# A change to a kernel

A Trainium2 kernel in Tile for eight cores. Each change is traced through the code before it is run; then its result is given, and at the end why.

## The inputs

From the reference program:

~~~python
D_MODEL = 1024
BATCH = 1
SEQ = 1024
DEPTH = 1
GRID_W = 64
MIX_WIDTH = D_MODEL
NA_HEADS = 8
NA_HEAD_DIM = 64
NA_WIDTH = NA_HEADS * NA_HEAD_DIM
NA_WIN_R = 8
NA_WIN_C = 16
NA_QCB = 16
NA_KCB = 32
NA_NCB = GRID_W // NA_QCB
HG_HEADS = 4
HG_DK = 128
HG_DV = 128
HG_FDIM = HG_HEADS * HG_DK
HG_WIDTH = HG_HEADS * HG_DV
HG_CHUNK = 64
D_FF = 4 * D_MODEL
RMS_EPS = 1e-6
SPLIT_SIZES = (NA_WIDTH, NA_WIDTH, NA_WIDTH, HG_FDIM, HG_FDIM, HG_FDIM, HG_WIDTH, HG_WIDTH)
D_IN_PROJ = 3 * NA_WIDTH + 3 * HG_FDIM + 2 * HG_WIDTH
kernel_name = "hybrid_natten_hgrn2_encoder_block"
_drawn_inputs = setup_float32
def setup_float32(seed: int = 0) -> dict:
    key = jax.random.key(0)
    ks = jax.random.split(key, 14)
    f32 = jnp.float32
    nrm = lambda k, shape, s: jax.random.normal(k, shape, f32) * s
    return {
        "x": jax.random.normal(ks[0], (BATCH, SEQ, D_MODEL), f32),
        "w_in": nrm(ks[1], (DEPTH, D_MODEL, D_IN_PROJ), D_MODEL ** -0.5),
        "w_out": nrm(ks[2], (DEPTH, MIX_WIDTH, D_MODEL), MIX_WIDTH ** -0.5),
        "attn_norm_w": 1.0 + nrm(ks[3], (DEPTH, D_MODEL), 0.02),
        "mlp_norm_w": 1.0 + nrm(ks[4], (DEPTH, D_MODEL), 0.02),
        "q_norm_w": 1.0 + nrm(ks[5], (DEPTH, NA_HEAD_DIM), 0.02),
        "k_norm_w": 1.0 + nrm(ks[6], (DEPTH, NA_HEAD_DIM), 0.02),
        "rpb": nrm(ks[7], (DEPTH, NA_HEADS, 2 * NA_WIN_R - 1, 2 * NA_WIN_C - 1), 0.02),
        "hg_norm_w": 1.0 + nrm(ks[8], (DEPTH, HG_DV), 0.02),
        "lb_fwd": 1.0 + nrm(ks[9], (DEPTH + 1, HG_FDIM), 0.1),
        "lb_bwd": 1.0 + nrm(ks[10], (DEPTH + 1, HG_FDIM), 0.1),
        "w_up": nrm(ks[11], (DEPTH, D_MODEL, D_FF), D_MODEL ** -0.5),
        "w_down": nrm(ks[12], (DEPTH, D_FF, D_MODEL), D_FF ** -0.5),
    }
def setup_float32(seed=0):
    import zlib
    import numpy as np
    out = dict(_drawn_inputs(seed))
    spreads = {}
    factors = {'attn_norm_w': 3.204,
     'mlp_norm_w': 10.432,
     'q_norm_w': 8.0,
     'k_norm_w': 8.0,
     'rpb': 64.0,
     'hg_norm_w': 6.439}
    for name, (base, spread) in spreads.items():
        noise = np.random.default_rng([zlib.crc32(name.encode()), seed]).standard_normal(out[name].shape)
        drawn = base * np.exp(spread * noise) if base else spread * noise
        out[name] = __import__('jax').numpy.asarray(drawn.astype(out[name].dtype))
    for name, factor in factors.items():
        out[name] = (out[name] * factor).astype(out[name].dtype)
    return out
def setup_inputs():
    return {k: jnp.asarray(v).astype(jnp.bfloat16) for k, v in setup_float32(0).items()}
~~~

## The kernel

This version passes the check below. Lines that stand in the diff are not repeated here, as marked.

~~~python
import numpy as np
import concourse.bass as bass
from concourse import mybir
F32 = mybir.dt.float32
BF = mybir.dt.bfloat16
U8 = mybir.dt.uint8
ALU = mybir.AluOpType
ACT = mybir.ActivationFunctionType
AX = mybir.AxisListType
NEG = -1.0e9
def input_shard_spec():
    return {}
def _bf16(a):
    import ml_dtypes
    return np.ascontiguousarray(a).astype(ml_dtypes.bfloat16)
def _tables():
    full = np.zeros((2, 128, 896), np.float32)
    inter = np.zeros((2, 128, 640), np.float32)
    for o in range(2):
        for qr in range(2):
            for qc in range(64):
                qcol = 63 - qc if o else qc
                st = min(max(qcol - 8, 0), 48)
                for kc in range(64):
                    kcol = 63 - kc if o else kc
                    bad = not (st <= kcol < st + 16)
                    for j in range(14):
                        if bad:
                            full[o, qr * 64 + qc, j * 64 + kc] = NEG
                    for j in range(10):
                        dr = j - 4 - qr
                        ok = (-4 <= dr <= 3) if o == 0 else (-3 <= dr <= 4)
                        if bad or not ok:
                            inter[o, qr * 64 + qc, j * 64 + kc] = NEG
    eye = np.eye(128, dtype=np.float32)
    perm = np.stack([eye, eye[::-1]])
    return full, inter, perm
def _level_masks():
    m = np.zeros((6, 128, 32), np.uint8)
    for p in range(128):
        j = p % 32
        m[0, p, j] = 1
        for n, s in enumerate((1, 2, 4, 8, 16)):
            for i in range(32):
                if i // (2 * s) == j // (2 * s) and i // s == j // s + 1:
                    m[n + 1, p, i] = 1
    return np.ascontiguousarray(m.transpose(1, 0, 2))
def kernel(tc, ins, outs):
    nc = tc.nc
    V, S, G, T = nc.vector, nc.scalar, nc.gpsimd, nc.tensor
# ... lines 51 to 143 stand in the diff
        deps = ([bulk[-2]] if len(bulk) > 1 else []) + ([after] if after is not None else [])
# ... lines 145 to 188 stand in the diff
        if flip[0] % 2:
# ... lines 190 to 221 stand in the diff
    V.tensor_copy(out=rp2[:], in_=pr1[:])
    pr2 = pa(F32, [15, 31])
# ... lines 224 to 249 stand in the diff
    fch = [ph.tile([128, 512], F32, name=f"fch{i}") for i in range(2)]
    ktok = ph.tile([128, 8, 128], BF, name="ktok")
    def hg_levels(hf):
        q, k = qt[hf], kt[hf]
        V.memset(adg[hf][:], 0.0)
        pd = pw([128, 6, 128])
        pf = pa()
        def small(n, qq):
            for c in range(4):
                for r in range(4):
                    lo = c * 128 + r * 32
                    T.matmul(
                        pd[r * 32 : r * 32 + 32, n, c * 32 : c * 32 + 32],
                        k[:, lo : lo + 32],
                        qq[:, lo : lo + 32],
                        start=True,
                        stop=True,
                        tile_position=(0, r * 32),
                    )
            V.copy_predicated(
                out=adg[hf][:],
                mask=lvl[:, n, :].unsqueeze(1).broadcast_to([128, 4, 32]),
                data=pd[:, n, :].rearrange("p (c i) -> p c i", i=32),
            )
        small(0, q0[hf])
        fcur = f1[hf][:]
        foff = 0
        for n, s in enumerate((1, 2, 4, 8, 16, 32, 64)):
            if s <= 16:
                small(n + 1, q)
            elif s == 32:
                for c in range(4):
                    for r in (0, 64):
                        lo = c * 128 + r
                        T.matmul(pf[r : r + 32, lo + 32 : lo + 64], k[:, lo : lo + 32], q[:, lo + 32 : lo + 64], start=True, stop=True, tile_position=(0, r))
            else:
                for c in range(4):
                    lo = c * 128
                    T.matmul(pf[0:64, lo + 64 : lo + 128], k[:, lo : lo + 64], q[:, lo + 64 : lo + 128], start=True, stop=True, tile_position=(0, 0))
            nb = 512 // (2 * s)
            fv = fcur.rearrange("p (n t) -> p n t", t=2)
            qv = q[:].rearrange("p (n t s) -> p n t s", t=2, s=s)
            kv = k[:].rearrange("p (n t s) -> p n t s", t=2, s=s)
            V.tensor_tensor(out=qv[:, :, 1, :], in0=qv[:, :, 1, :], in1=fv[:, :, 0].unsqueeze(2).broadcast_to([128, nb, s]), op=ALU.mult)
            G.tensor_tensor(out=kv[:, :, 0, :], in0=kv[:, :, 0, :], in1=fv[:, :, 1].unsqueeze(2).broadcast_to([128, nb, s]), op=ALU.mult)
            nxt = fch[hf][:, foff : foff + nb]
            G.tensor_tensor(out=nxt, in0=fv[:, :, 0], in1=fv[:, :, 1], op=ALU.mult)
            fcur = nxt
            foff += nb
        pfv = pf[:].rearrange("p (c i) -> p c i", i=128)
        cs = slice(hf * 4, hf * 4 + 4)
        S.copy(out=a_sb[0:64, cs, 64:128], in_=pfv[0:64, :, 64:128])
        S.copy(out=a_sb[0:32, cs, 32:64], in_=pfv[0:32, :, 32:64])
        S.copy(out=a_sb[64:96, cs, 96:128], in_=pfv[64:96, :, 96:128])
        for r in range(4):
# ... lines 305 to 317 stand in the diff
        n = 4 if hf == 0 else 3
        for c in range(n):
            cc = hf * 4 + c
            T.matmul(pu[:, c * 128 : (c + 1) * 128], ktok[:, cc, :], hv[:, cc, :], start=True, stop=True)
        for c in range(n):
            cc = hf * 4 + c
            src = pu[:, c * 128 : (c + 1) * 128]
            if cc == 0:
                V.tensor_copy(out=sst[:, 1, :], in_=src)
            else:
                V.scalar_tensor_tensor(out=sst[:, cc + 1, :], in0=sst[:, cc, :], scalar=f128[hf][:, c : c + 1], in1=src, op0=ALU.mult, op1=ALU.add)
        po = pa()
        for c in range(4):
            cc = hf * 4 + c
            o = po[:, c * 128 : (c + 1) * 128]
            T.matmul(o, a_sb[:, cc, :], hv[:, cc, :], start=True, stop=cc == 0)
            if cc:
                T.matmul(o, qt[hf][:, c * 128 : (c + 1) * 128], sst[:, cc, :], start=False, stop=True)
        for c in range(4):
# ... lines 337 to 404 stand in the diff
    for k in range(8):
        T.matmul(pg[:], xoT[:, k, :], w_g[:, k, :], start=k == 0, stop=k == 7)
    tg = ph.tile([128, 512], F32, tag="junk", name="tg", bufs=2)
    S.activation(out=tg[:], in_=pg[:], func=ACT.Tanh, scale=0.5)
    V.tensor_scalar(out=tg[:], in0=tg[:], scalar1=0.5, scalar2=0.5, op0=ALU.mult, op1=ALU.add)
    V.tensor_tensor(out=sg[:], in0=pg[:], in1=tg[:], op=ALU.mult)
    for k in range(4, 8):
        G.tensor_scalar(out=w_out[:, k, :], in0=w_out[:, k, :], scalar1=prmT[:, 14:15], scalar2=1.0, op0=ALU.mult, op1=ALU.mult)
    with tc.collective(replica_groups=groups, shared_outs=[recv[:]], sems=1) as cc:
        inc = cc.remote_dma_broadcast_einops(recv[:], snd[:], remote_sem=cc.sems[0], rearrange="R P S F -> S P R F")
        arrived = cc.wait_inc(cc.sems[0], inc, acquire=[recv[:]])
    for j in range(N_EARLY, 16):
        load_up(j, arrived if j == N_EARLY else None)
    es1.close()
    mp = es.enter_context(tc.sbuf_pool(name="mlp", bufs=1))
    w_dn = mp.tile([128, 32, 1024], BF, name="w_dn")
    wdn_d = ins["w_down"][0].rearrange("(k p) c -> p k c", p=128)
    for j in range(16):
        bulk_dma(w_dn[:, j * 2 : (j + 1) * 2, :], wdn_d[:, j * 2 : (j + 1) * 2, :])
# ... lines 424 to 436 stand in the diff
    ors = mp.tile([128, 4], F32, name="ors")
    V.reduce_sum(out=oss[:], in_=osq[:].rearrange("p (h v) -> p h v", v=128), axis=AX.X)
    rstd(ors[:], oss[:], 128, 4)
    yh = mp.tile([128, 512], BF, name="yh")
    for h in range(4):
        hs = slice(h * 128, (h + 1) * 128)
# ... lines 443 to 469 stand in the diff
    V.reciprocal(out=r2[:], in_=r2[:])
    aT = mp.tile([128, 32, 128], BF, name="aT")
    for j in range(8):
        pu = pa()
        for b in range(4):
            for k in range(8):
                T.matmul(pu[:, b * 128 : (b + 1) * 128], w_up[:, k, j * 512 + b * 128 : j * 512 + (b + 1) * 128], hwT[:, k, :], start=k == 0, stop=k == 7)
        rl = mp.tile([128, 512], BF, tag="rl", name="rl", bufs=3)
        S.activation(out=rl[:], in_=pu[:], func=ACT.Relu)
        V.tensor_tensor(out=aT[:, j * 4 : j * 4 + 4, :].rearrange("p k t -> p (k t)"), in0=rl[:], in1=rl[:], op=ALU.mult)
    NP = 4
# ... lines 481 to 496 stand in the diff
        for a0, hb, src in ((1, 15, gv[64:128, :, 0, :]), (0, 14, gv[0:64, :, 1, :])):
            dst = bass.AP(out.tensor if hasattr(out, "tensor") else out, hb * 65536 + n * cw, [[1024, 64], [-131072, 4], [1, cw]])
            SP.dma_start(out=dst, in_=src)
    es.close()
~~~

## The check

Each version is built for the chip and then run in the instruction-level simulator with its race detector on. The run must end, and the outputs must be finite and agree with the reference within bounds. A version can fail by a data race, a semaphore race, a deadlock, NaN or inf, wrong values, a read of memory that it has not written, or a refusal by the build. The simulator fills memory that was never written with NaN and refuses most reads of bytes that still belong to an earlier tile. Tile gives a tile its slot at its first write; tiles of one tag take their slots in the order in which the code first writes them, while other ready work may be reordered; a deadlock over slots is found when the kernel is built.

## Change 1, to the kernel above

~~~diff
--- before.py
+++ after.py
@@ -51,93 +51,94 @@
     x = ins["x"]
     out = outs[0]
     groups = [list(range(8))]
-    pid = nc.sync.snap(nc.sync.partition_id())
-    odd = nc.sync.snap(pid % 2)
-    hgh = nc.sync.snap(pid // 2)
+    SP = nc.sync
+    pid = SP.snap(SP.partition_id())
+    odd = SP.snap(pid % 2)
+    hgh = SP.snap(pid // 2)
+    apid = S.snap(S.partition_id())
+    aodd = S.snap(apid % 2)
+    ahgh = S.snap(apid // 2)
     full_np, inter_np, perm_np = _tables()
-    mask_d = nc.inline_tensor(_bf16(np.concatenate([full_np, inter_np], axis=2)[:, ::-1]), "mask_tab")
-    perm_d = nc.inline_tensor(_bf16(perm_np), "perm_tab")
+    tabs_np = -np.concatenate([full_np, inter_np], axis=2)
+    perms_np = np.concatenate([perm_np, np.stack([np.eye(128, dtype=np.float32)] * 2), np.stack([np.eye(128, dtype=np.float32)[::-1]] * 2)], axis=2)
+    perms_np = np.concatenate([perms_np, np.zeros((2, 128, 1), np.float32)], axis=2)
+    perms_np[1, :, 384] = 1.0
+    mask_d = nc.inline_tensor(_bf16(tabs_np), "mask_tab")
+    perm_d = nc.inline_tensor(_bf16(perms_np), "perm_tab")
     lvl_d = nc.inline_tensor(_level_masks(), "lvl_tab")
-    odd_np = np.zeros((2, 128, 1), np.float32)
-    odd_np[1] = 1.0
-    odd_d = nc.inline_tensor(odd_np, "odd_tab")
     rpb_pad = nc.dram_tensor("rpb_pad", [15, 128], BF)
     from contextlib import ExitStack
     es = ExitStack()
     wpool = es.enter_context(tc.sbuf_pool(name="wts", bufs=1))
     psum = es.enter_context(tc.psum_pool(name="psum", bufs=1))
-    def pa(dt=F32, shape=None, bufs=4):
+    def pa(dt=F32, shape=None):
         n = 512 if dt == F32 else 1024
-        return psum.tile(shape or [128, n], dt, tag="pa", name="pa", bufs=bufs)
+        return psum.tile(shape or [128, n], dt, tag="pa", name="pa", bufs=4)
     def pw(shape):
         return psum.tile(shape, F32, tag="pw", name="pw", bufs=2)
-    ident = wpool.tile([128, 128], BF, name="ident")
-    anti = wpool.tile([128, 128], BF, name="anti")
+    perms = wpool.tile([128, 385], BF, name="perms")
+    perm, ident, anti = perms[:, 0:128], perms[:, 128:256], perms[:, 256:384]
     w_out = wpool.tile([128, 8, 1024], BF, name="w_out")
     w_up = wpool.tile([128, 8, 4096], BF, name="w_up")
     x_own = wpool.tile([128, 1024], BF, name="x_own")
     sg = wpool.tile([128, 512], F32, name="sg")
-    mlpw = wpool.tile([128, 1024], BF, name="mlpw")
     recv = wpool.tile([128, 8, 192], BF, name="recv")
     prmT = wpool.tile([128, 24], F32, name="prmT")
     mhalf = wpool.tile([128, 16], F32, name="mhalf")
+    eps = wpool.tile([128, 1], F32, name="eps")
     es1 = ExitStack()
     ph = es1.enter_context(tc.sbuf_pool(name="ph1", bufs=1))
     xs = [ph.tile([128, 1024], BF, name=f"xs{m}") for m in range(8)]
     xT = ph.tile([128, 8, 1024], BF, name="xT")
-    perm = ph.tile([128, 128], BF, name="perm")
     w_t = ph.tile([128, 8, 320], BF, name="w_t")
     w_q = ph.tile([128, 8, 128], BF, name="w_q")
     w_f = ph.tile([128, 8, 128], BF, name="w_f")
     w_g = ph.tile([128, 8, 512], BF, name="w_g")
     prm = ph.tile([24, 128], BF, name="prm")
-    oddt = ph.tile([128, 1], F32, name="oddt")
     masks = ph.tile([128, 1536], BF, name="masks")
     tab = ph.tile([128, 1536], BF, name="tab")
     lvl = ph.tile([128, 6, 32], U8, name="lvl")
-    SP = nc.sync
+    rp = ph.tile([15, 31], BF, name="rp")
+    pm15 = ph.tile([15, 15], BF, name="pm15")
+    pm31 = ph.tile([31, 31], BF, name="pm31")
     wi = ins["w_in"][0].rearrange("(k p) c -> p k c", p=128)
+    S.preload_act_table(ACT.Sqrt)
+    V.memset(prm[:], 0.0)
+    V.memset(eps[:], 1e-6)
     V.memset(mhalf[:], -0.5)
-    V.memset(prm[:], 0.0)
-    id24 = ph.tile([24, 24], BF, name="id24")
-    SP.dma_start(out=id24[:], in_=perm_d[0, 0:24, 0:24])
-    SP.dma_start(out=perm[:], in_=perm_d[bass.ds(odd, 1), :, :].rearrange("o p c -> (o p) c"))
-    for m in range(4):
+    wz = ph.tile([128, 1024], BF, tag="xo", name="wz")
+    V.memset(wz[:, 0:640], 0.0)
+    def load_x(m):
         off = SP.snap(odd * ((7 - 2 * m) * 128) + m * 128)
         SP.dma_start(out=xs[m][:], in_=x[0, bass.ds(off, 128), :])
-    rp = ph.tile([15, 31], BF, name="rp")
-    SP.dma_start(out=rp[:], in_=ins["rpb"][0, bass.ds(pid, 1), :, :].rearrange("o r c -> (o r) c"))
-    pm15 = ph.tile([15, 15], BF, name="pm15")
-    pm31 = ph.tile([31, 31], BF, name="pm31")
-    o15 = SP.snap(odd * 113)
-    o31 = SP.snap(odd * 97)
-    SP.dma_start(out=pm15[:], in_=perm_d[bass.ds(odd, 1), 0:15, bass.ds(o15, 15)].rearrange("o p c -> (o p) c"))
-    SP.dma_start(out=pm31[:], in_=perm_d[bass.ds(odd, 1), 0:31, bass.ds(o31, 31)].rearrange("o p c -> (o p) c"))
-    SP.dma_start(out=ident[:], in_=perm_d[0, :, :])
-    SP.dma_start(out=anti[:], in_=perm_d[1, :, :])
-    SP.dma_start(out=prm[0:8, :], in_=ins["attn_norm_w"][0].rearrange("(k p) -> k p", p=128))
-    SP.dma_start(out=prm[8:10, :], in_=ins["lb_fwd"][:, bass.ds(SP.snap(hgh * 128), 128)])
-    SP.dma_start(out=prm[10:12, :], in_=ins["lb_bwd"][:, bass.ds(SP.snap(hgh * 128), 128)])
-    SP.dma_start(out=prm[12:13, 0:64], in_=ins["q_norm_w"][:, :])
-    SP.dma_start(out=prm[13:14, 0:64], in_=ins["k_norm_w"][:, :])
-    SP.dma_start(out=prm[14:15, :], in_=ins["hg_norm_w"][:, :])
-    SP.dma_start(out=oddt[:], in_=odd_d[bass.ds(odd, 1), :, :].rearrange("o p c -> (o p) c"))
+    def one(ap):
+        return ap.rearrange("o p c -> (o p) c")
+    S.dma_start(out=perms[:], in_=one(perm_d[bass.ds(aodd, 1), :, :]))
+    S.dma_start(out=prm[0:8, :], in_=ins["attn_norm_w"][0].rearrange("(k p) -> k p", p=128))
+    S.dma_start(out=prm[8:10, :], in_=ins["lb_fwd"][:, bass.ds(S.snap(ahgh * 128), 128)])
+    S.dma_start(out=prm[10:12, :], in_=ins["lb_bwd"][:, bass.ds(S.snap(ahgh * 128), 128)])
+    S.dma_start(out=prm[12:13, 0:64], in_=ins["q_norm_w"][:, :])
+    S.dma_start(out=prm[13:14, 0:64], in_=ins["k_norm_w"][:, :])
+    S.dma_start(out=prm[14:15, :], in_=ins["hg_norm_w"][:, :])
+    S.dma_start(out=prm[16:24, :], in_=ins["mlp_norm_w"][0].rearrange("(k p) -> k p", p=128))
+    S.dma_start(out=rp[:], in_=one(ins["rpb"][0, bass.ds(apid, 1), :, :]))
+    S.dma_start(out=pm15[:], in_=one(perm_d[bass.ds(aodd, 1), 0:15, bass.ds(S.snap(aodd * 113), 15)]))
+    S.dma_start(out=pm31[:], in_=one(perm_d[bass.ds(aodd, 1), 0:31, bass.ds(S.snap(aodd * 97), 31)]))
+    for m in range(4):
+        load_x(m)
     SP.dma_start(out=w_f[:], in_=wi[:, :, bass.ds(SP.snap(hgh * 128 + 2048 + odd * 512), 128)])
     SP.dma_start(out=w_q[:], in_=wi[:, :, bass.ds(SP.snap(hgh * 128 + 1536), 128)])
     for m in range(4, 8):
-        off = SP.snap(odd * ((7 - 2 * m) * 128) + m * 128)
-        SP.dma_start(out=xs[m][:], in_=x[0, bass.ds(off, 128), :])
+        load_x(m)
     for g in range(2):
         SP.dma_start(out=w_t[:, :, g * 64 : g * 64 + 64], in_=wi[:, :, bass.ds(SP.snap(pid * 64 + g * 512), 64)])
     SP.dma_start(out=w_t[:, :, 128:256], in_=wi[:, :, bass.ds(SP.snap(hgh * 128 + 3072), 128)])
     SP.dma_start(out=w_t[:, :, 256:320], in_=wi[:, :, bass.ds(SP.snap(pid * 64 + 1024), 64)])
-    SP.dma_start(out=masks[:], in_=mask_d[bass.ds(odd, 1), :, :].rearrange("o p c -> (o p) c"))
     SP.dma_start(out=lvl[:], in_=lvl_d[:, :, :])
+    SP.dma_start(out=masks[:], in_=one(mask_d[bass.ds(odd, 1), :, :]))
     e0 = SP.snap((pid + odd * (15 - 2 * pid)) % 16)
     SP.dma_start(out=x_own[0:64, :], in_=x[0, bass.ds(SP.snap(e0 * 64), 64), :])
     SP.dma_start(out=x_own[64:128, :], in_=x[0, bass.ds(SP.snap((15 - e0) * 64), 64), :])
-    SP.dma_start(out=w_g[:], in_=wi[:, :, 3584:4096])
-    SP.dma_start(out=mlpw[:], in_=ins["mlp_norm_w"][0:1, :].partition_broadcast(128).rearrange("p o c -> p (o c)"))
     bulk = []
     def bulk_dma(out, in_, after=None):
         d = SP.dma_start(out=out, in_=in_)
@@ -145,44 +146,37 @@
         for prev in deps:
             tc.add_manual_dep(d.ins, prev.ins.name, mybir.DependencyInfo(mybir.DependencyClass.Sync, mybir.DependencyReason.DATA), reason="pace")
         bulk.append(d)
-    wout_d = ins["w_out"][0].rearrange("(k p) c -> p k c", p=128)
-    for j in range(4):
-        bulk_dma(w_out[:, 2 * j : 2 * j + 2, :], wout_d[:, 2 * j : 2 * j + 2, :])
-    wup_d = ins["w_up"][0].rearrange("(k p) c -> p k c", p=128)
-    def load_up(j, after=None):
-        bulk_dma(w_up[:, :, j * 256 : (j + 1) * 256], wup_d[:, :, j * 256 : (j + 1) * 256], after)
-    N_EARLY = 10
-    for j in range(N_EARLY):
-        load_up(j)
+    pz = pa()
+    for _ in range(14):
+        T.matmul(pz[:], wz[:, 0:128], wz[:, 128:640], start=True, stop=True)
     pp = pa(BF, [128, 24])
-    T.transpose(pp[:], prm[:], id24[:])
+    T.transpose(pp[:], prm[:], perms[0:24, 128:152])
     V.tensor_copy(out=prmT[:], in_=pp[:])
     c1 = ph.tile([128, 1], F32, name="c1")
     c0 = ph.tile([128, 1], F32, name="c0")
     nc1 = ph.tile([128, 1], F32, name="nc1")
-    df = ph.tile([128, 3], F32, name="df")
+    df = ph.tile([128, 4], F32, name="df")
+    V.tensor_copy(out=df[:, 3:4], in_=perms[:, 384:385])
     V.tensor_tensor(out=df[:, 0:1], in0=prmT[:, 8:9], in1=prmT[:, 9:10], op=ALU.subtract)
     V.tensor_tensor(out=df[:, 1:2], in0=prmT[:, 10:11], in1=prmT[:, 11:12], op=ALU.subtract)
     V.tensor_tensor(out=df[:, 2:3], in0=df[:, 1:2], in1=df[:, 0:1], op=ALU.subtract)
-    V.scalar_tensor_tensor(out=df[:, 0:1], in0=df[:, 2:3], scalar=oddt[:, 0:1], in1=df[:, 0:1], op0=ALU.mult, op1=ALU.add)
-    S.activation(out=df[:, 1:2], in_=df[:, 0:1], func=ACT.Tanh, scale=0.5)
-    V.tensor_scalar(out=c1[:], in0=df[:, 1:2], scalar1=-0.25, scalar2=0.25, op0=ALU.mult, op1=ALU.add)
-    V.tensor_scalar(out=c0[:], in0=df[:, 1:2], scalar1=0.25, scalar2=0.75, op0=ALU.mult, op1=ALU.add)
-    V.tensor_scalar(out=nc1[:], in0=c1[:], scalar1=-1.0, scalar2=None, op0=ALU.mult)
+    V.scalar_tensor_tensor(out=df[:, 0:1], in0=df[:, 2:3], scalar=df[:, 3:4], in1=df[:, 0:1], op0=ALU.mult, op1=ALU.add)
     qkw = ph.tile([64, 1], F32, name="qkw")
-    V.tensor_scalar(out=qkw[:], in0=prmT[0:64, 12:13], scalar1=prmT[0:64, 13:14], scalar2=0.125, op0=ALU.mult, op1=ALU.mult)
+    V.tensor_scalar(out=qkw[:], in0=prmT[0:64, 12:13], scalar1=prmT[0:64, 13:14], scalar2=-0.125, op0=ALU.mult, op1=ALU.mult)
     def rstd(dst, ss, n, cols):
         G.tensor_scalar(out=dst, in0=ss, scalar1=1.0 / n, scalar2=1e-6, op0=ALU.mult, op1=ALU.add)
         G.tensor_tensor(out=dst, in0=dst, in1=mhalf[:, 0:cols], op=ALU.pow)
+    def rstd_act(dst, ss, n):
+        S.activation(out=dst, in_=ss, func=ACT.Sqrt, scale=1.0 / n, bias=eps[:])
+        V.reciprocal(out=dst, in_=dst)
     ss = ph.tile([128, 9], F32, name="ss")
     rs = ph.tile([128, 9], F32, name="rs")
-    def norm_block(m, tile, on_act):
+    def square_sum(m, tile, on_act):
         junk = ph.tile([128, 1024], BF, tag="junk", name="junk", bufs=2)
         if on_act:
             S.activation(out=junk[:], in_=tile[:], func=ACT.Square, accum_out=ss[:, m : m + 1])
         else:
             V.tensor_tensor_reduce(out=junk[:], in0=tile[:], in1=tile[:], op0=ALU.mult, op1=ALU.add, scale=1.0, scalar=0.0, accum_out=ss[:, m : m + 1])
-        rstd(rs[:, m : m + 1], ss[:, m : m + 1], 1024, 1)
     flip = [0]
     def evict_scaled(o, i, col):
         flip[0] += 1
@@ -190,32 +184,49 @@
             V.tensor_scalar(out=o, in0=i, scalar1=col, scalar2=None, op0=ALU.mult)
         else:
             S.activation(out=o, in_=i, func=ACT.Copy, scale=col)
-    for m in range(8):
-        norm_block(m, xs[m], m % 2 == 0)
-        V.tensor_scalar(out=xs[m][:], in0=xs[m][:], scalar1=rs[:, m : m + 1], scalar2=None, op0=ALU.mult)
+    def norm_pair(m):
+        square_sum(m, xs[m], True)
+        square_sum(m + 1, xs[m + 1], False)
+        rstd_act(rs[:, m : m + 2], ss[:, m : m + 2], 1024)
+        for i in (m, m + 1):
+            V.tensor_scalar(out=xs[i][:], in0=xs[i][:], scalar1=rs[:, i : i + 1], scalar2=None, op0=ALU.mult)
+    norm_pair(0)
+    norm_pair(2)
     th = [ph.tile([128, 512], F32, name=f"th{i}") for i in range(2)]
     f1 = [ph.tile([128, 512], F32, name=f"f1{i}") for i in range(2)]
     qt = [ph.tile([128, 512], BF, name=f"qt{i}") for i in range(2)]
     kt = [ph.tile([128, 512], BF, name=f"kt{i}") for i in range(2)]
     q0 = [ph.tile([128, 512], BF, name=f"q0{i}") for i in range(2)]
-    def half_proj(hf):
+    def transpose_half(hf):
         tok = slice(hf * 512, hf * 512 + 512)
         for k in range(8):
             pt = pa(BF, [128, 512])
             for b in range(4):
-                T.transpose(pt[:, b * 128 : (b + 1) * 128], xs[hf * 4 + b][:, k * 128 : (k + 1) * 128], perm[:])
+                T.transpose(pt[:, b * 128 : (b + 1) * 128], xs[hf * 4 + b][:, k * 128 : (k + 1) * 128], perm)
             evict_scaled(xT[:, k, tok], pt[:], prmT[:, k : k + 1])
+    def project_half(hf):
+        tok = slice(hf * 512, hf * 512 + 512)
         pf = pa()
         for k in range(8):
             T.matmul(pf[:], w_f[:, k, :], xT[:, k, tok], start=k == 0, stop=k == 7)
+        pq = pa()
+        for k in range(8):
+            T.matmul(pq[:], w_q[:, k, :], xT[:, k, tok], start=k == 0, stop=k == 7)
         S.activation(out=th[hf][:], in_=pf[:], func=ACT.Tanh, scale=0.5)
         V.tensor_scalar(out=f1[hf][:], in0=th[hf][:], scalar1=c1[:], scalar2=c0[:], op0=ALU.mult, op1=ALU.add)
         G.tensor_scalar(out=kt[hf][:], in0=th[hf][:], scalar1=nc1[:], scalar2=c1[:], op0=ALU.mult, op1=ALU.add)
-        pq = pa()
-        for k in range(8):
-            T.matmul(pq[:], w_q[:, k, :], xT[:, k, tok], start=k == 0, stop=k == 7)
         S.copy(out=q0[hf][:], in_=pq[:])
         V.tensor_tensor(out=qt[hf][:], in0=pq[:], in1=f1[hf][:], op=ALU.mult)
+    transpose_half(0)
+    norm_pair(4)
+    norm_pair(6)
+    S.activation(out=df[:, 1:2], in_=df[:, 0:1], func=ACT.Tanh, scale=0.5)
+    V.tensor_scalar(out=c1[:], in0=df[:, 1:2], scalar1=-0.25, scalar2=0.25, op0=ALU.mult, op1=ALU.add)
+    V.tensor_scalar(out=c0[:], in0=df[:, 1:2], scalar1=0.25, scalar2=0.75, op0=ALU.mult, op1=ALU.add)
+    V.tensor_scalar(out=nc1[:], in0=c1[:], scalar1=-1.0, scalar2=None, op0=ALU.mult)
+    project_half(0)
+    transpose_half(1)
+    project_half(1)
     pr1 = pa(F32, [31, 15])
     T.matmul(pr1[:], rp[:], pm15[:], start=True, stop=True)
     rp2 = ph.tile([31, 15], BF, name="rp2")
@@ -224,26 +235,22 @@
     T.matmul(pr2[:], rp2[:], pm31[:], start=True, stop=True)
     rpp = ph.tile([15, 128], BF, name="rpp")
     V.memset(rpp[:], 0.0)
-    V.tensor_copy(out=rpp[:, 48:79], in_=pr2[:])
-    G.dma_start(out=rpb_pad[:, :], in_=rpp[:])
+    V.tensor_scalar(out=rpp[:, 48:79], in0=pr2[:], scalar1=-1.0, scalar2=None, op0=ALU.mult)
+    SP.dma_start(out=rpb_pad[:, :], in_=rpp[:])
     rel = ph.tile([128, 896], BF, name="rel")
     for qr in range(2):
         src = bass.AP(rpb_pad, qr * 128, [[1, 64], [128, 14], [1, 64]])
-        G.dma_start(out=rel[qr * 64 : qr * 64 + 64, :].rearrange("p (j c) -> p j c", c=64), in_=src)
-    G.tensor_tensor(out=tab[:, 0:896], in0=rel[:], in1=masks[:, 0:896], op=ALU.add)
-    G.tensor_tensor(out=tab[:, 896:1536], in0=rel[:, 128:768], in1=masks[:, 896:1536], op=ALU.add)
-    half_proj(0)
-    half_proj(1)
-    qkr = ph.tile([128, 8, 128], F32, name="qkr")
-    hv = ph.tile([128, 8, 128], BF, name="hv")
-    va = ph.tile([128, 8, 64], BF, name="va")
-    for m in range(8):
-        pt = pa(F32, [128, 320])
-        for k in range(8):
-            T.matmul(pt[:], xT[:, k, m * 128 : (m + 1) * 128], w_t[:, k, :], start=k == 0, stop=k == 7)
-        S.copy(out=qkr[:, m, :], in_=pt[:, 0:128])
-        V.tensor_copy(out=hv[:, m, :], in_=pt[:, 128:256])
-        S.copy(out=va[:, m, :], in_=pt[:, 256:320])
+        SP.dma_start(out=rel[qr * 64 : qr * 64 + 64, :].rearrange("p (j c) -> p j c", c=64), in_=src)
+    SP.dma_start(out=w_g[:], in_=wi[:, :, 3584:4096])
+    wout_d = ins["w_out"][0].rearrange("(k p) c -> p k c", p=128)
+    for j in range(4):
+        bulk_dma(w_out[:, 2 * j : 2 * j + 2, :], wout_d[:, 2 * j : 2 * j + 2, :])
+    wup_d = ins["w_up"][0].rearrange("(k p) c -> p k c", p=128)
+    def load_up(j, after=None):
+        bulk_dma(w_up[:, :, j * 256 : (j + 1) * 256], wup_d[:, :, j * 256 : (j + 1) * 256], after)
+    N_EARLY = 13
+    for j in range(N_EARLY):
+        load_up(j)
     a_sb = ph.tile([128, 8, 128], BF, name="a_sb")
     G.memset(a_sb[:], 0.0)
     adg = [ph.tile([128, 4, 32], BF, name=f"adg{i}") for i in range(2)]
@@ -305,13 +312,84 @@
             G.tensor_copy(out=a_sb[r * 32 : r * 32 + 32, cs, r * 32 : r * 32 + 32], in_=adg[hf][r * 32 : r * 32 + 32, :, :])
         pt = pa(BF, [128, 512])
         for c in range(4):
-            T.transpose(pt[:, c * 128 : (c + 1) * 128], k[:, c * 128 : (c + 1) * 128], ident[:])
+            T.transpose(pt[:, c * 128 : (c + 1) * 128], k[:, c * 128 : (c + 1) * 128], ident)
         S.copy(out=ktok[:, cs, :].rearrange("p c d -> p (c d)"), in_=pt[:])
         return fcur
     f128 = [hg_levels(0), hg_levels(1)]
+    qkr = ph.tile([128, 8, 128], F32, name="qkr")
+    hv = ph.tile([128, 8, 128], BF, name="hv")
+    va = ph.tile([128, 8, 64], BF, name="va")
+    for m in range(8):
+        pt = pa(F32, [128, 320])
+        for k in range(8):
+            T.matmul(pt[:], xT[:, k, m * 128 : (m + 1) * 128], w_t[:, k, :], start=k == 0, stop=k == 7)
+        S.copy(out=qkr[:, m, :], in_=pt[:, 0:128])
+        V.tensor_copy(out=hv[:, m, :], in_=pt[:, 128:256])
+        S.copy(out=va[:, m, :], in_=pt[:, 256:320])
+    for lo, hi in ((0, 512), (512, 896)):
+        pt = pa(F32, [128, hi - lo])
+        T.matmul(pt[:], anti, rel[:, lo:hi], start=True, stop=True)
+        V.tensor_tensor(out=tab[:, lo:hi], in0=pt[:], in1=masks[:, lo:hi], op=ALU.add)
+        a, b = max(lo, 128), min(hi, 768)
+        V.tensor_tensor(out=tab[:, a + 768 : b + 768], in0=pt[:, a - lo : b - lo], in1=masks[:, a + 768 : b + 768], op=ALU.add)
     snd = ph.tile([128, 8, 192], BF, name="snd")
     def send_slots(b):
         return (2 * b, 2 * b + 1) if b < 4 else (2 * (7 - b) + 1, 2 * (7 - b))
+    qss = ph.tile([128, 16], F32, name="qss")
+    qrs = ph.tile([128, 16], F32, name="qrs")
+    qkn = ph.tile([128, 8, 128], BF, name="qkn")
+    qT = ph.tile([64, 1024], BF, name="qT")
+    kT = ph.tile([64, 1024], BF, name="kT")
+    for hf in range(2):
+        cs = slice(hf * 4, hf * 4 + 4)
+        c8 = slice(hf * 8, hf * 8 + 8)
+        sq = ph.tile([128, 4, 128], F32, tag="sq", name="sq")
+        S.activation(out=sq[:], in_=qkr[:, cs, :], func=ACT.Square)
+        V.reduce_sum(out=qss[:, c8], in_=sq[:].rearrange("p m (t d) -> p (m t) d", d=64), axis=AX.X)
+        rstd(qrs[:, c8], qss[:, c8], 64, 8)
+        V.tensor_tensor(
+            out=qkn[:, cs, :].rearrange("p m (t d) -> p (m t) d", d=64),
+            in0=qkr[:, cs, :].rearrange("p m (t d) -> p (m t) d", d=64),
+            in1=qrs[:, c8].unsqueeze(2).broadcast_to([128, 8, 64]),
+            op=ALU.mult,
+        )
+        pt = pa(BF, [64, 1024])
+        for m in range(4):
+            T.transpose(pt[:, m * 128 : (m + 1) * 128], qkn[:, hf * 4 + m, 0:64], ident)
+            T.transpose(pt[:, 512 + m * 128 : 512 + (m + 1) * 128], qkn[:, hf * 4 + m, 64:128], ident)
+        S.activation(out=qT[:, hf * 512 : hf * 512 + 512], in_=pt[:, 0:512], func=ACT.Copy, scale=qkw[:])
+        V.tensor_copy(out=kT[:, hf * 512 : hf * 512 + 512], in_=pt[:, 512:1024])
+    for m in range(8):
+        if m < 2:
+            k0, nk, t0 = 0, 4, (3 - m) * 128
+        elif m < 6:
+            k0, nk, t0 = m - 2, 5, 896
+        else:
+            k0, nk, t0 = 4, 4, (4 - m + 3) * 128
+        w = nk * 128
+        sc = pw([128, 640])
+        for lo, hi in ((0, 512), (512, w)):
+            if hi > lo:
+                T.matmul(sc[:, lo:hi], qT[:, m * 128 : (m + 1) * 128], kT[:, k0 * 128 + lo : k0 * 128 + hi], start=True, stop=True)
+        nm = ph.tile([128, 1], F32, tag="nm", name="nm", bufs=3)
+        sb = ph.tile([128, 640], F32, tag="sb", name="sb", bufs=2)
+        V.tensor_tensor_reduce(out=sb[:, 0:w], in0=sc[:, 0:w], in1=tab[:, t0 : t0 + w], op0=ALU.add, op1=ALU.min, scale=1.0, scalar=3.0e38, accum_out=nm[:])
+        p_sb = ph.tile([128, 640], BF, tag="p_sb", name="p_sb", bufs=3)
+        rsum = ph.tile([128, 1], F32, tag="rsum", name="rsum", bufs=3)
+        S.activation(out=p_sb[:, 0:w], in_=sb[:, 0:w], func=ACT.Exp, bias=nm[:], scale=-1.0, accum_out=rsum[:])
+        rin = ph.tile([128, 1], F32, tag="rin", name="rin", bufs=3)
+        V.reciprocal(out=rin[:], in_=rsum[:])
+        pt = pa(BF, [128, 640])
+        for b in range(nk):
+            T.transpose(pt[:, b * 128 : (b + 1) * 128], p_sb[:, b * 128 : (b + 1) * 128], ident)
+        pT = ph.tile([128, 640], BF, tag="pT", name="pT", bufs=3)
+        V.tensor_copy(out=pT[:, 0:w], in_=pt[:, 0:w])
+        py = pa(F32, [128, 64])
+        for b in range(nk):
+            T.matmul(py[:], pT[:, b * 128 : (b + 1) * 128], va[:, k0 + b, :], start=b == 0, stop=b == nk - 1)
+        lo, hi = send_slots(m)
+        V.tensor_scalar(out=snd[0:64, lo, 0:64], in0=py[0:64, :], scalar1=rin[0:64, :], scalar2=None, op0=ALU.mult)
+        V.tensor_scalar(out=snd[64:128, hi, 0:64], in0=py[64:128, :], scalar1=rin[64:128, :], scalar2=None, op0=ALU.mult)
     sst = ph.tile([128, 8, 128], BF, name="sst")
     for hf in range(2):
         pu = pa()
@@ -337,68 +415,14 @@
             lo, hi = send_slots(hf * 4 + c)
             S.copy(out=snd[0:64, lo, 64:192], in_=po[0:64, c * 128 : (c + 1) * 128])
             V.tensor_copy(out=snd[64:128, hi, 64:192], in_=po[64:128, c * 128 : (c + 1) * 128])
-    qss = ph.tile([128, 16], F32, name="qss")
-    qrs = ph.tile([128, 16], F32, name="qrs")
-    qkn = ph.tile([128, 8, 128], BF, name="qkn")
-    qT = ph.tile([64, 1024], BF, name="qT")
-    kT = ph.tile([64, 1024], BF, name="kT")
-    for hf in range(2):
-        cs = slice(hf * 4, hf * 4 + 4)
-        c8 = slice(hf * 8, hf * 8 + 8)
-        sq = ph.tile([128, 4, 128], F32, tag="sq", name="sq")
-        S.activation(out=sq[:], in_=qkr[:, cs, :], func=ACT.Square)
-        V.reduce_sum(out=qss[:, c8], in_=sq[:].rearrange("p m (t d) -> p (m t) d", d=64), axis=AX.X)
-        rstd(qrs[:, c8], qss[:, c8], 64, 8)
-        V.tensor_tensor(
-            out=qkn[:, cs, :].rearrange("p m (t d) -> p (m t) d", d=64),
-            in0=qkr[:, cs, :].rearrange("p m (t d) -> p (m t) d", d=64),
-            in1=qrs[:, c8].unsqueeze(2).broadcast_to([128, 8, 64]),
-            op=ALU.mult,
-        )
-        pt = pa(BF, [64, 1024])
-        for m in range(4):
-            T.transpose(pt[:, m * 128 : (m + 1) * 128], qkn[:, hf * 4 + m, 0:64], ident[:])
-            T.transpose(pt[:, 512 + m * 128 : 512 + (m + 1) * 128], qkn[:, hf * 4 + m, 64:128], ident[:])
-        S.activation(out=qT[:, hf * 512 : hf * 512 + 512], in_=pt[:, 0:512], func=ACT.Copy, scale=qkw[:])
-        V.tensor_copy(out=kT[:, hf * 512 : hf * 512 + 512], in_=pt[:, 512:1024])
-    for m in range(8):
-        if m < 2:
-            k0, nk, t0 = 0, 4, (3 - m) * 128
-        elif m < 6:
-            k0, nk, t0 = m - 2, 5, 896
-        else:
-            k0, nk, t0 = 4, 4, (4 - m + 3) * 128
-        w = nk * 128
-        sc = pw([128, 640])
-        for lo, hi in ((0, 512), (512, w)):
-            if hi > lo:
-                T.matmul(sc[:, lo:hi], anti[:], tab[:, t0 + lo : t0 + hi], start=True, stop=False)
-                T.matmul(sc[:, lo:hi], qT[:, m * 128 : (m + 1) * 128], kT[:, k0 * 128 + lo : k0 * 128 + hi], start=False, stop=True)
-        nm = ph.tile([128, 1], F32, tag="nm", name="nm", bufs=3)
-        V.tensor_reduce(out=nm[:], in_=sc[:, 0:w], axis=AX.X, op=ALU.max, negate=True)
-        p_sb = ph.tile([128, 640], BF, tag="p_sb", name="p_sb", bufs=3)
-        rsum = ph.tile([128, 1], F32, tag="rsum", name="rsum", bufs=3)
-        S.activation(out=p_sb[:, 0:w], in_=sc[:, 0:w], func=ACT.Exp, bias=nm[:], accum_out=rsum[:])
-        rin = ph.tile([128, 1], F32, tag="rin", name="rin", bufs=3)
-        V.reciprocal(out=rin[:], in_=rsum[:])
-        pt = pa(BF, [128, 640])
-        for b in range(nk):
-            T.transpose(pt[:, b * 128 : (b + 1) * 128], p_sb[:, b * 128 : (b + 1) * 128], ident[:])
-        pT = ph.tile([128, 640], BF, tag="pT", name="pT", bufs=3)
-        V.tensor_copy(out=pT[:, 0:w], in_=pt[:, 0:w])
-        py = pa(F32, [128, 64])
-        for b in range(nk):
-            T.matmul(py[:], pT[:, b * 128 : (b + 1) * 128], va[:, k0 + b, :], start=b == 0, stop=b == nk - 1)
-        lo, hi = send_slots(m)
-        V.tensor_scalar(out=snd[0:64, lo, 0:64], in0=py[0:64, :], scalar1=rin[0:64, :], scalar2=None, op0=ALU.mult)
-        V.tensor_scalar(out=snd[64:128, hi, 0:64], in0=py[64:128, :], scalar1=rin[64:128, :], scalar2=None, op0=ALU.mult)
-    norm_block(8, x_own, True)
-    xo = ph.tile([128, 1024], BF, name="xo")
+    square_sum(8, x_own, True)
+    rstd(rs[:, 8:9], ss[:, 8:9], 1024, 1)
+    xo = ph.tile([128, 1024], BF, tag="xo", name="xo")
     V.tensor_scalar(out=xo[:], in0=x_own[:], scalar1=rs[:, 8:9], scalar2=None, op0=ALU.mult)
     xoT = ph.tile([128, 8, 128], BF, name="xoT")
     pt = pa(BF, [128, 1024])
     for k in range(8):
-        T.transpose(pt[:, k * 128 : (k + 1) * 128], xo[:, k * 128 : (k + 1) * 128], ident[:])
+        T.transpose(pt[:, k * 128 : (k + 1) * 128], xo[:, k * 128 : (k + 1) * 128], ident)
     for k in range(8):
         V.tensor_scalar(out=xoT[:, k, :], in0=pt[:, k * 128 : (k + 1) * 128], scalar1=prmT[:, k : k + 1], scalar2=None, op0=ALU.mult)
     pg = pa()
@@ -424,13 +448,13 @@
     mixT = mp.tile([128, 8, 128], BF, name="mixT")
     pm = pa(BF, [128, 512])
     for r in range(4):
-        T.transpose(pm[0:64, r * 128 : (r + 1) * 128], recv[:, 2 * r, 0:64], ident[:])
-        T.transpose(pm[64:128, r * 128 : (r + 1) * 128], recv[:, 2 * r + 1, 0:64], anti[:])
+        T.transpose(pm[0:64, r * 128 : (r + 1) * 128], recv[:, 2 * r, 0:64], ident)
+        T.transpose(pm[64:128, r * 128 : (r + 1) * 128], recv[:, 2 * r + 1, 0:64], anti)
     S.copy(out=mixT[:, 0:4, :].rearrange("p k t -> p (k t)"), in_=pm[:])
     po = pa()
     rv = recv[:].rearrange("p (h d) f -> p h d f", d=2)
-    T.matmul(po[:].rearrange("p (h v) -> p h v", v=128), ident[:], rv[:, :, 0, 64:192], start=True, stop=False)
-    T.matmul(po[:].rearrange("p (h v) -> p h v", v=128), anti[:], rv[:, :, 1, 64:192], start=False, stop=True)
+    T.matmul(po[:].rearrange("p (h v) -> p h v", v=128), ident, rv[:, :, 0, 64:192], start=True, stop=False)
+    T.matmul(po[:].rearrange("p (h v) -> p h v", v=128), anti, rv[:, :, 1, 64:192], start=False, stop=True)
     osq = mp.tile([128, 512], F32, name="osq")
     S.activation(out=osq[:], in_=po[:], func=ACT.Square)
     oss = mp.tile([128, 4], F32, name="oss")
@@ -443,27 +467,28 @@
         V.scalar_tensor_tensor(out=yh[:, hs], in0=po[:, hs], scalar=ors[:, h : h + 1], in1=sg[:, hs], op0=ALU.mult, op1=ALU.mult)
     pm2 = pa(BF, [128, 512])
     for h in range(4):
-        T.transpose(pm2[:, h * 128 : (h + 1) * 128], yh[:, h * 128 : (h + 1) * 128], ident[:])
+        T.transpose(pm2[:, h * 128 : (h + 1) * 128], yh[:, h * 128 : (h + 1) * 128], ident)
     S.copy(out=mixT[:, 4:8, :].rearrange("p k t -> p (k t)"), in_=pm2[:])
-    hres = mp.tile([128, 1024], F32, name="hres")
+    hres = mp.tile([128, 1024], BF, name="hres")
     pho = [pa(), pa()]
     for k in range(8):
         for n in range(2):
             T.matmul(pho[n][:], mixT[:, k, :], w_out[:, k, n * 512 : (n + 1) * 512], start=k == 0, stop=k == 7)
-    hw = mp.tile([128, 1024], BF, name="hw")
     hwT = mp.tile([128, 8, 128], BF, name="hwT")
     hss = mp.tile([128, 2], F32, name="hss")
     hjunk = mp.tile([128, 512], BF, name="hjunk")
     for n in range(2):
         ns = slice(n * 512, (n + 1) * 512)
         V.tensor_tensor(out=hres[:, ns], in0=pho[n][:], in1=x_own[:, ns], op=ALU.add)
-        V.tensor_tensor(out=hw[:, ns], in0=hres[:, ns], in1=mlpw[:, ns], op=ALU.mult)
-        S.activation(out=hjunk[:], in_=hres[:, ns], func=ACT.Square, accum_out=hss[:, n : n + 1])
         pt = pa(BF, [128, 512])
         for b in range(4):
             k = n * 4 + b
-            T.transpose(pt[:, b * 128 : (b + 1) * 128], hw[:, k * 128 : (k + 1) * 128], ident[:])
-        V.tensor_copy(out=hwT[:, n * 4 : n * 4 + 4, :].rearrange("p k t -> p (k t)"), in_=pt[:])
+            T.transpose(pt[:, b * 128 : (b + 1) * 128], hres[:, k * 128 : (k + 1) * 128], ident)
+        for b in range(4):
+            k = n * 4 + b
+            evict_scaled(hwT[:, k, :], pt[:, b * 128 : (b + 1) * 128], prmT[:, 16 + k : 17 + k])
+    for n in range(2):
+        S.activation(out=hjunk[:], in_=hres[:, n * 512 : n * 512 + 512], func=ACT.Square, accum_out=hss[:, n : n + 1])
     r2 = mp.tile([128, 1], F32, name="r2")
     V.tensor_tensor(out=r2[:], in0=hss[:, 0:1], in1=hss[:, 1:2], op=ALU.add)
     V.tensor_scalar(out=r2[:], in0=r2[:], scalar1=1.0 / 1024, scalar2=1e-6, op0=ALU.mult, op1=ALU.add)
@@ -481,16 +506,20 @@
     cw = 1024 // NP
     fin = [mp.tile([128, cw], BF, name=f"fin{n}") for n in range(NP)]
     got = [mp.tile([128, 8, cw], BF, name=f"got{n}") for n in range(NP)]
+    ov = out[0].rearrange("(a d t) c -> t a d c", d=2, t=64)
+    with tc.collective(replica_groups=groups, shared_outs=[g[:] for g in got], sems=NP) as cc:
+        incs = []
+        for n in range(NP):
+            ns = slice(n * cw, (n + 1) * cw)
+            pd = pa(F32, [128, cw])
+            for k in range(32):
+                T.matmul(pd[:], aT[:, k, :], w_dn[:, k, ns], start=k == 0, stop=k == 31)
+            V.scalar_tensor_tensor(out=fin[n][:], in0=pd[:], scalar=r2[:], in1=hres[:, ns], op0=ALU.mult, op1=ALU.add)
+            incs.append(cc.remote_dma_broadcast_einops(got[n][:], fin[n][:], remote_sem=cc.sems[n], repeat="R p f -> S p R f"))
+        for n in range(NP):
+            cc.wait_inc(cc.sems[n], incs[n], acquire=[got[n][:]])
     for n in range(NP):
         ns = slice(n * cw, (n + 1) * cw)
-        pd = pa(F32, [128, cw])
-        for k in range(32):
-            T.matmul(pd[:], aT[:, k, :], w_dn[:, k, ns], start=k == 0, stop=k == 31)
-        V.scalar_tensor_tensor(out=fin[n][:], in0=pd[:], scalar=r2[:], in1=hres[:, ns], op0=ALU.mult, op1=ALU.add)
-        with tc.collective(replica_groups=groups, shared_outs=[got[n][:]], sems=1) as cc:
-            inc = cc.remote_dma_broadcast_einops(got[n][:], fin[n][:], remote_sem=cc.sems[0], repeat="R p f -> S p R f")
-            cc.wait_inc(cc.sems[0], inc, acquire=[got[n][:]])
-        ov = out[0].rearrange("(a d t) c -> t a d c", d=2, t=64)
         gv = got[n][:].rearrange("p (a d) c -> p a d c", d=2)
         SP.dma_start(out=ov[:, 0:4, 0, ns], in_=gv[0:64, :, 0, :])
         SP.dma_start(out=ov[:, 0:4, 1, ns], in_=gv[64:128, :, 1, :])
~~~

### Trace

1. The hunks in the diff's order.
 - Tables: `mask_tab` is negated and loses its row reversal. `perm_tab` grows to 385 columns. `odd_tab` goes.
 - Tiles: `perms` replaces `ident`, `anti`, `perm`, `id24` and `oddt`. `mlpw` goes, and `eps` and `wz` (tag `xo`) are new.
 - Parameter loads move to the scalar queue. `prm[16:24]` gets the mlp norm weights.
 - Bulk loads and `w_g` move later, and `N_EARLY` goes from 10 to 13.
 - Warm-up matmuls write `pz`. Norms run in pairs with Sqrt. `half_proj` is split in two.
 - rpb: the sign is flipped, the DMAs move from `G` to `SP`, and `tab` is built by an `anti` matmul.
 - Attention moves ahead of the `sst` section. It uses the new tile `sb` and `tensor_tensor_reduce`.
 - MLP: `hres` becomes BF, `hw` goes, and the weight is applied at eviction.
 - Output: one collective with four semaphores.

2. Table columns. `perms_np` is 128+128+128+1 = 385 wide: parity permutation 0:128, eye 128:256, reversed eye 256:384, parity flag 384. The views `perm, ident, anti` match. For an odd core `pm15` takes columns 113..127 of rows 0..14 of the reversed eye, where row i has its one at 127-i, so it is a 15x15 reversal. The old `id24` becomes `perms[0:24, 128:152]`, an identity. These close.

3. Is `df[:, 3:4]` written before its read? `V.tensor_copy(out=df[:, 3:4], in_=perms[:, 384:385])` precedes the `scalar_tensor_tensor`. Columns 0, 1 and 2 are also written before use. The Tanh of `df` now sits after `norm_pair(6)`, but `c0` and `nc1` are first read in `project_half(0)`, which comes later, and `c1` is written before `nc1` is formed from it. This closes.

4. `prmT[:, 16+k]`. `prm` is 24 rows, zeroed, then rows 0:15 and 16:24 are loaded. The transpose and copy cover 24 columns, so k=0 reads column 16 and k=7 reads column 23. Element k*128+p of the norm weight lands on partition p, which is the layout of `hwT[:, k, :]`. This closes.

5. Warm-up. `wz[:, 0:640]` is zeroed and the reads are 0:128 and 128:640, inside it. `pz` is never read, so its slot can free after the fourteen matmuls. `wz` and the later `xo` share one slot of 2048 bytes, with `xo` written much later. This closes.

6. Sign and orientation of attention. The old bias was `anti` times (rel + reversed mask). The new one is `anti` times rel plus the unreversed mask, which is the same matrix. With `qkw` at -0.125, `rpp` negated and masks +1e9, `sb` holds -s. The min gives -max, and `Exp` with scale -1 and bias `nm` gives exp(s - max). `tab` pieces: the first trip writes 0:512 and 896:1280 from `pt[128:512]`; the second writes 512:896 and 1280:1536 from `pt[0:256]`. All 1536 columns are filled, so no unwritten column remains.

7. PSUM. `pa` has 4 slots of one bank. `pw` has 2 slots, and [128,640] F32 is 2560 bytes, or two banks each, making eight in all. Matmul pieces 0:512 and 512:640 sit in separate banks, each with start and stop. The new reduce takes one PSUM input (`sc`) and one SBUF input (`tab`), which respects the one-PSUM-input rule of the Trainium skill's page "PSUM — Partial Sum Buffer". In the MLP, `pho` holds two slots and `pt` cycles in the other two. No slot cycle appears.

8. The rpb path. Could `SP` block for ever on the store of `rpp`? It needs `pr2`, which needs `rp`, `pm15` and `pm31` from the scalar queue, and projections whose loads precede it on `SP`. `w_g` is first needed after attention. No cycle. The largest index read from `rpb_pad` is 128+63+1664+63 = 1918, inside 1920. The read after the write stays a declared dependency on one tensor. This closes on the printed lines.

9. Final collective. Four semaphores serve four sends and four waits, one each. `got[n]` is read only after its own acquire, and all waits precede the stores. No semaphore is shared.

10. Is there still SBUF space? `sb` adds 2 x 2560 = 5120 bytes to a crowded pool while `ph` and `wts` are both live. Small tiles are counted at 32-byte padding.
 - `wts`: `perms` 800, `w_out` 16384, `w_up` 65536, `x_own` 2048, `sg` 2048, `recv` 3072, `prmT` 96, `mhalf` 64, `eps` 32. Sum 90080.
 - `ph`, loads: `xs` 16384, `xT` 16384, `w_t` 5120, `w_q` and `w_f` 4096, `w_g` 8192, `prm` 256, `masks` and `tab` 6144, `lvl` 192, `rp`/`pm15`/`pm31` 160, `xo` 2048. Running 58976.
 - Scalars `c1`, `c0`, `nc1`, `df`, `qkw`, `ss`, `rs` 288; `junk` 4096; `th` and `f1` 8192; `qt`, `kt`, `q0` 6144; `rp2` 32, `rpp` 256, `rel` 1792. Running 79776.
 - `a_sb` 2048, `adg` 512, `fch` 4096, `ktok` 2048, `qkr` 4096, `hv` 2048, `va` 1024, `snd` 3072. Running 98720.
 - `qss` and `qrs` 128, `qkn` 2048, `qT` and `kT` 4096, `sq` 2048, `nm`/`rsum`/`rin` 288, `sb` 5120, `p_sb` 3840, `pT` 3840, `sst` 2048, `xoT` 2048. Sum 124224.
 - Total 214304. The Trainium skill's page "SBUF — State Buffer" gives about 208 KiB usable, 224 less 16 of descriptor scratch: 212992. The total is over by 1312.

11. Does the same count agree with the passing version? Old `wts`: `ident` and `anti` 512 in place of `perms`, plus `mlpw` 2048, no `eps`: 91808. Old `ph`: 124224 - 5120 + `perm` 256 + `id24` 64 + `oddt` 32 = 119456. Total 211264, which fits with 1728 to spare. The net growth of 3040 exceeds that slack. Dropping the padding saves only some hundreds of bytes, so the new total still exceeds 212992.

12. Weighing. Data flow, signs, PSUM slots and semaphores trace clean. The one fault is space: the two pools' slots sum past the usable partition, and that would be met at the build, before any run. The doubt lies in the limit being stated as approximate and in how the pool packs slots. The forecast is a refusal by the build.

Verdict before the run: the build refuses it (chance of passing: 42 in 100).

### Result

The version was refused by the build.

~~~text
ValueError: Not enough space for pool "ph1" with 121.3125 kb per partition, max_allocated=0 in MemoryType.SB. There was 119.875 kb per partition left
Pool allocated at kernel.py:113
~~~

## Trying a fix

Step 10 found it: the message's 121.3125 kb for `ph1` is exactly its 124224 bytes, and 119.875 kb left is 122752, short by 1472. `sb` set it off. Letting `xoT` reuse the dead slot of tag `sq` returns 2048 bytes and keeps both `sb` buffers.

~~~diff
--- before.py
+++ after.py
@@ -420,5 +420,5 @@
     xo = ph.tile([128, 1024], BF, tag="xo", name="xo")
     V.tensor_scalar(out=xo[:], in0=x_own[:], scalar1=rs[:, 8:9], scalar2=None, op0=ALU.mult)
-    xoT = ph.tile([128, 8, 128], BF, name="xoT")
+    xoT = ph.tile([128, 8, 128], BF, tag="sq", name="xoT")
     pt = pa(BF, [128, 1024])
     for k in range(8):
~~~

`sq` and `xoT` both take 2048 bytes, so `ph1` falls to 122176, which leaves 576 under the 122752 available. Both `sq` tiles are written and reduced before `xoT` is first written, so the slot order has no cycle. The later `mlp` pool needs roughly 105 KB and fits. What remains is a fault that the refusal hid, in the reordered projections, the attention arithmetic or the merged collective; the trace found none there. Chance of passing: 77 in 100.

The patched version passed the check.

The patched version passed: with `xoT` in the slot of `sq`, `ph1` fits, and no later fault showed. The patch cures the shortage. It gives up only the separate slot: the first write of `xoT` now waits for the last use of `sq`, which stands earlier in the code. Tag `sq` on the equally large `sst` is another place, untested. The patched version was not run on a chip.

## Why change 1 failed

The rule comes from the message: pool `ph1` must fit in what remains of a partition after `wts`.

The new `sb` costs 5120 bytes in `ph1`. Removing `perm`, `id24` and `oddt` returns 256 + 64 + 32 = 352 padded bytes, so `ph1` grows by 4768. `wts` shrinks by 1728: `mlpw`, `ident` and `anti` (2560) go, while `perms` (800) and `eps` (32) arrive. The net growth is 3040 against 1568 bytes that the passing kernel had spare under this limit.

Before the change `sq` and `xoT` could each keep a slot of their own, because no `sb` existed.

On a chip. The build refuses this version, so no program exists and nothing reaches a chip.

The trace in hindsight. The forecast was right. Step 10 decided it: its `ph` sum equals the size in the message exactly. Its "over by 1312" is false: the shortage is 1472, because, with `wts` at step 10's count of 90080 (the message does not print it), the room for both pools is 90080 + 122752 = 212832, 160 below the 212992 assumed. For the same reason "1728 to spare" in step 11 is 212832 - 211264 = 1568. The growth of 3040 stands. The message settles the doubt about the approximate limit in step 12. The doubts closed in steps 2 to 9 agree with the pass of the patched version, which differs only in the tag of `xoT`. No second fault was named.

To carry over. When a change adds or enlarges a tile, add all pools that are live together in padded bytes, with `bufs` and each tag counted once at its largest tile, against the usable partition, and net off the tiles removed from each pool.
